# A change to a kernel

A Trainium2 kernel in raw Bass. Each change is traced through the code before it is run; then its result is given, and at the end why.

## The inputs

From the reference program:

~~~python
D_MODEL = 1024
BATCH = 1
SEQ = 2048
DEPTH = 1
CHUNK = 64
N_MEM = 256
ROPE_THETA = 10000.0
EPS = 1e-6
NEG = -1e30
SWA_HEADS = 8
SWA_KV_HEADS = 2
SWA_GROUP = SWA_HEADS // SWA_KV_HEADS
SWA_HEAD_DIM = 64
SWA_WINDOW = 128
SWA_WIN_CHUNKS = SWA_WINDOW // CHUNK
MLA_HEADS = 4
MLA_Q_RANK = 192
MLA_KV_RANK = 128
MLA_NOPE_DIM = 64
MLA_ROPE_DIM = 32
MLA_QK_DIM = MLA_NOPE_DIM + MLA_ROPE_DIM
MLA_V_DIM = 64
MLA_QBLOCK = 128
MEM_HEADS = 4
MEM_HEAD_DIM = 64
COL_SWA_Q = SWA_HEADS * SWA_HEAD_DIM
COL_SWA_K = SWA_KV_HEADS * SWA_HEAD_DIM
COL_SWA_V = SWA_KV_HEADS * SWA_HEAD_DIM
COL_MLA_Q = MLA_Q_RANK
COL_MLA_KV = MLA_KV_RANK
COL_MLA_KR = MLA_ROPE_DIM
COL_MEM_Q = MEM_HEADS * MEM_HEAD_DIM
COL_SIZES = (COL_SWA_Q, COL_SWA_K, COL_SWA_V, COL_MLA_Q, COL_MLA_KV, COL_MLA_KR, COL_MEM_Q)
D_IN = sum(COL_SIZES)
SPLIT_POINTS = tuple(int(v) for v in np.cumsum(COL_SIZES)[:-1])
D_FF = 4 * D_MODEL
kernel_name = "hybrid_swa_mla_memxattn_block"
def setup_inputs(seed: int = 0) -> dict:
    key = jax.random.key(seed)
    ks = jax.random.split(key, 24)
    f32 = jnp.float32
    def w(k, shape, fan_in):
        return jax.random.normal(k, shape, f32) * (fan_in ** -0.5)
    def gain(k, shape):
        return 1.0 + 0.02 * jax.random.normal(k, shape, f32)
    L = DEPTH
    return {
        "x": jax.random.normal(ks[0], (BATCH, SEQ, D_MODEL), f32),
        "mem": jax.random.normal(ks[1], (BATCH, N_MEM, D_MODEL), f32),
        "g_attn": gain(ks[2], (L, D_MODEL)),
        "w_in": w(ks[3], (L, D_MODEL, D_IN), D_MODEL),
        "swa_q_norm": gain(ks[4], (L, SWA_HEAD_DIM)),
        "swa_k_norm": gain(ks[5], (L, SWA_HEAD_DIM)),
        "swa_sinks": 0.5 * jax.random.normal(ks[6], (L, SWA_HEADS), f32),
        "mla_q_a_norm": gain(ks[7], (L, MLA_Q_RANK)),
        "mla_w_uq": w(ks[8], (L, MLA_Q_RANK, MLA_HEADS * MLA_QK_DIM), MLA_Q_RANK),
        "mla_kv_a_norm": gain(ks[9], (L, MLA_KV_RANK)),
        "mla_w_ukv": w(ks[10], (L, MLA_KV_RANK, MLA_HEADS * (MLA_NOPE_DIM + MLA_V_DIM)), MLA_KV_RANK),
        "mla_q_norm": gain(ks[11], (L, MLA_QK_DIM)),
        "mla_k_norm": gain(ks[12], (L, MLA_QK_DIM)),
        "mem_norm": gain(ks[13], (L, D_MODEL)),
        "mem_w_kv": w(ks[14], (L, D_MODEL, 2 * MEM_HEADS * MEM_HEAD_DIM), D_MODEL),
        "mem_q_norm": gain(ks[15], (L, MEM_HEAD_DIM)),
        "mem_k_norm": gain(ks[16], (L, MEM_HEAD_DIM)),
        "w_o": w(ks[17], (L, MIX_WIDTH, D_MODEL), MIX_WIDTH),
        "g_ffn": gain(ks[18], (L, D_MODEL)),
        "w_ff1": w(ks[19], (L, D_MODEL, D_FF), D_MODEL),
        "w_ff2": w(ks[20], (L, D_FF, D_MODEL), D_FF),
    }
def setup_inputs(seed=0):
    import zlib
    import numpy as np
    out = dict(_drawn_inputs(seed))
    spreads = {}
    factors = {'g_attn': 8.0,
     'swa_q_norm': 8.0,
     'swa_k_norm': 8.0,
     'swa_sinks': 8.0,
     'mla_q_a_norm': 8.0,
     'mla_kv_a_norm': 8.0,
     'mla_q_norm': 8.0,
     'mla_k_norm': 8.0,
     'mem_norm': 8.0,
     'mem_q_norm': 8.0,
     'mem_k_norm': 8.0,
     'g_ffn': 9.482}
    for name, (base, spread) in spreads.items():
        noise = np.random.default_rng([zlib.crc32(name.encode()), seed]).standard_normal(out[name].shape)
        drawn = base * np.exp(spread * noise) if base else spread * noise
        out[name] = __import__('jax').numpy.asarray(drawn.astype(out[name].dtype))
    for name, factor in factors.items():
        out[name] = (out[name] * factor).astype(out[name].dtype)
    return out
~~~

## The kernel

This version passes the check below. Parts that the changes do not touch are left out, as marked.

~~~python
from contextlib import ExitStack
import numpy as np
import concourse.bass as bass
from concourse import mybir
ALU = mybir.AluOpType
ACT = mybir.ActivationFunctionType
AX = mybir.AxisListType
F32 = mybir.dt.float32
F32R = mybir.dt.float32r
P = 128
SEQ, DM, FF = 2048, 1024, 4096
NMEM = 256
KD = DM // P
NT = SEQ // P
CHUNK = 64
EPS = 1e-6
THETA = 10000.0
SH, SKV, SD = 8, 2, 64
SG = SH // SKV
LH, LQR, LKR, LN, LR, LV = 4, 192, 128, 64, 32, 64
LD = LN + LR
MH, MD = 4, 64
# ... lines 23 to 26 left out
C_KR = C_KVA + LKR
C_MQ = C_KR + LR
DIN = C_MQ + MH * MD
CUTS = [(0, C_K), (C_K, C_KVA), (C_KVA, DIN)]
HP = SH // 2
MP = MH // 2
LC = LH * LD // P
# ... lines 34 to 54 left out
def wait(eng, sem, value, alone=True):
    if not isinstance(value, int) or value > 0:
        eng.wait_ge(sem, value)
    if alone and not isinstance(value, int) and eng.engine in ALONE:
        eng.sem_inc(ALONE[eng.engine], 1)
class Chain:
    def __init__(self, eng, sem, n, per_tile):
        self.eng, self.sem, self.n, self.per, self.k = eng, sem, n, per_tile, 0
    def add(self, ins):
        ins.then_inc(self.sem, 1)
        self.k += 1
# ... lines 66 to 70 left out
    def end(self):
# ... lines 72 to 77 left out
def products(pe, out, parts, st=None, first=True, last=True):
    n = len(parts) * 3
    j = 0
    for l_hi, l_lo, r_hi, r_lo in parts:
        for a, b in ((l_hi, r_hi), (l_hi, r_lo), (l_lo, r_hi)):
            ins = pe.matmul(out, a, b, start=(first and j == 0), stop=(last and j == n - 1))
            j += 1
    if st is not None:
        st.add(ins)
    return ins
def over_heads(ap, n):
    return ap.rearrange("p (a d) -> p a d", a=1).broadcast_to([ap.shape[0], n, ap.shape[1]])
def over_width(ap, d):
    return ap.rearrange("p (n a) -> p n a", a=1).broadcast_to([ap.shape[0], ap.shape[1], d])
UQ = 512
QT = UQ // P
CW = 512
RQ, RL = 5, 3
KP, KR, VR = 3, 3, 4
def rings(nc, ctx, base):
    R = dict(at=base)
# ... lines 99 to 138 stand in the diff
NE = 4
def early_visits(nc, ctx, A, S, R, x_at):
    def at(name, shape, off, dt=F32):
        return nc.alloc_sbuf_tensor_at(f"e_{name}", shape, dt, offset=off)
    sems = []
    def sem(name):
        sems.append(nc.alloc_semaphore(f"e_{name}"))
        return sems[-1]
    KB, HC = 1024, DM // 2
    w_at, m_at = R["at"], R["at"] + 32 * KB
    w_hi, w_lo = at("w_hi", [P, KD // 2, DM], w_at, F32R), at("w_lo", [P, KD // 2, DM], w_at + 16 * KB, F32R)
    m_hi = [at(f"m_hi{b}", [P, HP, P], m_at + 2 * KB * b, F32R) for b in range(2)]
    m_lo = [at(f"m_lo{b}", [P, HP, P], m_at + 4 * KB + 2 * KB * b, F32R) for b in range(2)]
    raw = [at(f"raw{k}", [P, DM], x_at + 4 * KB * k) for k in range(HP)]
    x2 = [at(f"x2{v}", [P, DM], x_at + 4 * KB * v) for v in range(NE)]
    swa = [at(f"swa{b}", [P, HP, P], o) for b, o in enumerate((x_at + 16 * KB, (nc.sbuf_usable_end - 2 * KB) // 32 * 32))]
    raw_loaded, swa_loaded = [sem(f"raw_loaded{k}") for k in range(HP)], [sem(f"swa_loaded{b}") for b in range(2)]
    w_hi_done, w_lo_dve, w_lo_pool = sem("w_hi_done"), sem("w_lo_dve"), sem("w_lo_pool")
    m_hi_done, m_lo_dve, m_lo_pool = sem("m_hi_done"), sem("m_lo_dve"), sem("m_lo_pool")
    y_made, added = sem("y_made"), sem("added")
# ... lines 159 to 164 stand in the diff
        else:
            eng.wait_ge(w_lo_pool, 1)
# ... lines 167 to 169 left out
    def load_swa(sp, v):
        if v >= 2:
            m_split_wait(sp, v - 2)
# ... lines 173 to 217 left out
    def add(dve, bank, v, a):
        dve.wait_ge(y_made, 2 * v + a + 1)
        dve.wait_ge(x_loaded[v], 16)
        part = x2[v][:, a * HC:(a + 1) * HC]
        dve.tensor_tensor(part, bank, part, ALU.add).then_inc(added, 1)
    def all_stored(eng):
        eng.wait_ge(stored, 16 * NE)
    return dict(w_hi=w_hi, w_lo=w_lo, load_raw=load_raw, load_swa=load_swa, load_x=load_x, store=store, split_w_hi=split_w_hi,
# ... lines 226 to 232 stand in the diff
    def over(name, shape, offset, dt=F32):
        return nc.alloc_sbuf_tensor_at("m_" + name, shape, dt, offset=offset)
    KB = 1024
    rows = [over("rows0", [P, DM], at["nrm"]), over("rows1", [P, DM], at["lh"])]
    w_raw, in_raw = over("w_raw", [P, KD, KVW], at["l_hi"]), over("in_raw", [P, KD, DIN], W["lo_at"])
    w_hi, w_lo = over("w_hi", [P, KD, KVW], at["mo"], F32R), over("w_lo", [P, KD, KVW], at["l_hi"], F32R)
    mT_hi = [xT_hi1, over("T_hi", [P, KD, P], at["proj"], F32R)]
# ... lines 240 to 246 stand in the diff
    stat = [sb(f"m_stat{b}", [P, 8]) for b in range(NMT)]
    half, junk = sb("m_half", [P, 8]), at["junk"]
    pT, pM, pK = banks
# ... lines 250 to 258 left out
    k_turned, k_hi_done, k_lo_done = sem("mem_k_turned"), sem("mem_k_hi_done"), sem("mem_k_lo_done")
    v_hi_done, ones_made, v_lo_done = sem("mem_v_hi_done"), sem("mem_ones_made"), sem("mem_v_lo_done")
    in_loaded = [sem(f"in_loaded{k}") for k in range(KD)]
    in_hi_done, in_lo_done = sem("in_hi_done"), sem("in_lo_done")
    stored = sem("mem_stored")
    def sync(sp):
# ... lines 265 to 277 left out
        for e, n in enumerate(("mem_k_norm", "mem_q_norm")):
            sp.dma_start(k_gain[:, e, :], A[n][0:1, :].broadcast_to([P, MD])).then_inc(k_gain_loaded, 16)
    def sync_stores(sp):
# ... lines 281 to 289 stand in the diff
        pool.wait_ge(half_made, 1)
    def gpsimd_means(pool):
        for b in range(NMT):
            pool.wait_ge(squared, b + 1)
            pool.tensor_scalar(stat[b][:, 0:1], stat[b][:, 0:1], 1.0 / DM, EPS, ALU.mult, ALU.add).then_inc(averaged, 1)
            pool.wait_ge(averaged, b + 1)
            pool.tensor_tensor(stat[b][:, 0:1], stat[b][:, 0:1], half[:, 0:1], ALU.pow).then_inc(rms, 1)
        for b in range(NMT):
            pool.wait_ge(k_summed, b + 1)
            pool.tensor_scalar(stat[b][:, 4:8], stat[b][:, 4:8], 1.0 / MD, EPS, ALU.mult, ALU.add).then_inc(k_averaged, 1)
            pool.wait_ge(k_averaged, b + 1)
            pool.tensor_tensor(stat[b][:, 4:8], stat[b][:, 4:8], half[:, 0:4], ALU.pow).then_inc(k_rms, 1)
# ... lines 302 to 332 left out
    def vector(dve):
# ... lines 334 to 336 left out
        for k in range(KD):
            dve.wait_ge(w_hi_done, k + 1)
            dve.scalar_tensor_tensor(out=w_lo[:, k, :], in0=w_raw[:, k, :], scalar=g_mem[:, k:k + 1],
                                     in1=w_hi[:, k, :].bitcast(F32), op0=ALU.mult, op1=ALU.subtract).then_inc(w_lo_done, 1)
    def vector_weights(dve):
        for k in range(KD):
            dve.wait_ge(in_hi_done, k + 1)
            dve.scalar_tensor_tensor(out=W["in_lo"][:, k, :], in0=in_raw[:, k, :], scalar=g_col[:, k:k + 1],
                                     in1=W["in_hi"][:, k, :].bitcast(F32), op0=ALU.mult, op1=ALU.subtract).then_inc(in_lo_done, 1)
        dve.wait_ge(k_gain_loaded, 32)
        dve.tensor_tensor(k_gain[:, 0, :], k_gain[:, 0, :], k_gain[:, 1, :], ALU.mult).then_inc(gain_made, 1)
        for b in range(NMT):
            dve.wait_ge(k_squared, b + 1)
            dve.tensor_reduce(stat[b][:, 4:8], sq[b][:, :].rearrange("p (h d) -> p h d", d=MD), AX.X, ALU.add).then_inc(k_summed, 1)
# ... lines 351 to 356 stand in the diff
        for b in range(NMT):
            dve.wait_ge(k_rms, b + 1)
            dve.tensor_tensor(kn[b][:, :, :], kv[:, b, 0:MH * MD].rearrange("p (h d) -> p h d", d=MD),
                              over_width(stat[b][:, 4:8], MD), ALU.mult).then_inc(k_scaled, 1)
        dve.wait_ge(gain_made, 1)
        for b in range(NMT):
            dve.wait_ge(k_scaled, b + 1)
            dve.tensor_tensor(kn[b][:, :, :], kn[b][:, :, :], over_heads(k_gain[:, 0, :], MH), ALU.mult).then_inc(k_normed, 1)
# ... lines 365 to 371 stand in the diff
            pe.wait_ge(rows_loaded[b], 16)
            for k in range(KD):
                ins = pe.transpose(pT[b][:, k, :], rows[b][:, k * P:(k + 1) * P], ident[:, :])
            ins.then_inc(rows_turned, 1)
        pe.wait_ge(mT_lo_done, 1)
    def tensor_products(pe):
        for b in range(NMT):
            pe.wait_ge(mT_lo_done, b + 1)
            for k in range(KD):
                if b == 0:
                    pe.wait_ge(w_lo_done, k + 1)
                ins = products(pe, pM[b], [(mT_hi[b][:, k, :], mT_lo[b][:, k, :], w_hi[:, k, :], w_lo[:, k, :])],
                               first=k == 0, last=k == KD - 1)
            ins.then_inc(made, 1)
    def tensor_keys(pe):
        for b in range(NMT):
            pe.wait_ge(k_normed, b + 1)
            for h in range(MH):
                ins = pe.transpose(pK[b][:, h, :], kn[b][:, h, :], ident[:, :])
            ins.then_inc(k_turned, 1)
# ... lines 392 to 398 stand in the diff
                scalar_keys=scalar_keys, vector=vector, vector_weights=vector_weights, vector_keys=vector_keys, tensor=tensor,
                tensor_products=tensor_products, tensor_keys=tensor_keys, weights_ready=weights_ready,
                stores_done=stores_done, keys_read=keys_read)
def front(nc, ctx, ident, A, S, W, R, X, E):
# ... lines 403 to 410 left out
    sems = list(E["sems"])
    with ExitStack() as c:
        def sb(name, shape, dt=F32):
            return c.enter_context(nc.sbuf_tensor("p_" + name, shape, dt))
        def ps(name, shape):
            return c.enter_context(nc.psum_tensor("p_" + name, shape, F32))
        def sem(name):
            sems.append(nc.alloc_semaphore("p_" + name))
            return sems[-1]
# ... lines 420 to 426 left out
        at["proj"] = nc.sbuf_base
        proj = sb("proj", [P, DIN])
        sq = sb("sq", [P, DIN])
# ... lines 430 to 436 stand in the diff
        sq_lq = sb("sq_lq", [P, LH, LD])
        at["lh"] = nc.sbuf_base
        lh = sb("lh", [P, 2, LH, LD])
# ... lines 440 to 442 left out
        m_hi, m_lo = sb("m_hi", [P, MP, P], F32R), sb("m_lo", [P, MP, P], F32R)
        sb("m_room", [P, 2 * MP, P])
# ... lines 445 to 450 left out
        l_hi = [sb(f"l_hi{j}", [P, LC, P], F32R) for j in range(2)]
# ... lines 452 to 456 left out
        k_hi = [sb(f"k_hi{b}", [P, SKV, 3, CHUNK], F32R) for b in range(2)]
        k_lo = [sb(f"k_lo{b}", [P, SKV, 3, CHUNK], F32R) for b in range(2)]
# ... lines 459 to 471 left out
        stat = sb("stat", [P, 16])
# ... lines 473 to 480 left out
        last_hi, last_lo = ([nc.alloc_sbuf_tensor_at(f"p_last_{x}{j}", [P, LC, P], F32R, offset=at["proj"] + (2 * j + e) * 2048)
                             for j in range(2)] for e, x in enumerate(("hi", "lo")))
# ... lines 483 to 512 left out
        scored, w_dve, exp_done, scaled = sem("scored"), sem("w_dve"), sem("exp_done"), sem("scaled")
        p_turned, p_hi_done, p_lo_done = sem("p_turned"), sem("p_hi_done"), sem("p_lo_done")
        weighed, out_made = sem("weighed"), sem("out_made")
        m_stored, lv_stored, l_stored, mo_stored = (R["front_" + n] for n in ("m_stored", "lv_stored", "l_stored", "mo_stored"))
        def steps(eng, body, drain, prepare=None, between=None):
# ... lines 518 to 538 left out
        with nc.Block() as block:
            @block.sync
            def _(sp):
                def span(t):
                    return bass.ds(t.n * P, P)
# ... lines 544 to 576 left out
                def store_mix(t):
                    wait(sp, out_made, (t.n + 1) * 2)
# ... lines 579 to 587 stand in the diff
                        sp.dma_start(dst[0].rearrange("c p t -> p c t")[:, :, span(t)], hi[j][:, :, :].bitcast(F32)).then_inc(l_stored[j], 16)
                        wait(sp, l_lo_done, t.n * 2 + 1 + j)
                        sp.dma_start(dst[1].rearrange("c p t -> p c t")[:, :, span(t)], lo[j][:, :, :].bitcast(F32)).then_inc(l_stored[j], 16)
# ... lines 591 to 651 left out
            def _(pool):
# ... lines 653 to 705 left out
                def scale_probs(t):
                    wait(pool, w_dve, (t.n + 1) * W_DVE)
                    pool.tensor_tensor(prob[:, :, 0:KEYS], prob[:, :, 0:KEYS], over_width(sums[:, :], KEYS), ALU.mult).then_inc(scaled, 1)
                def value_lows(t):
                    wait(pool, lv_hi_done, t.n + 1)
                    wait(pool, l_act, t.n * L_ACT + 3)
                    pool.tensor_tensor(lv[:, :, 1, 0:LV], lkv[:, :, LN:], lv[:, :, 0, 0:LV].bitcast(F32), ALU.subtract).then_inc(lv_lo_done, 1)
                def latent_roots(t, st):
                    wait(pool, l_dve, t.n * L_DVE + 3)
                    flat = stat_l[:, :, :].rearrange("p a h -> p (a h)")
                    st.link(pool.tensor_scalar(flat, flat, 1.0 / LD, EPS, ALU.mult, ALU.add))
                    st.link(pool.tensor_tensor(flat, flat, consts[:, 16:16 + 2 * LH], ALU.pow))
                def latent_gains(t, st):
                    wait(pool, l_dve, t.n * L_DVE + 6)
                    st.link(pool.tensor_tensor(lh[:, :, :, :], lh[:, :, :, :],
# ... lines 721 to 729 stand in the diff
                    E["split_w_lo"](pool, 3)
                    head_gains(tc, n)
# ... lines 732 to 753 stand in the diff
                        st = Chain(pool, n_pool, t.n, N_POOL)
                        head_roots(t, st)
# ... lines 756 to 758 left out
                    if live(t, NT):
                        wait(pool, x_squared, t.n + 1)
                        pool.tensor_scalar(stat_x[t.b][:, 1:2], stat_x[t.b][:, 0:1], 1.0 / DM, EPS, ALU.mult, ALU.add).then_inc(x_rms, 1)
# ... lines 762 to 984 left out
            def _(dve):
# ... lines 986 to 1015 left out
                def key_lows(t, st, after):
# ... lines 1017 to 1019 left out
                    st.add(dve.tensor_tensor(k_lo[1 - t.b][0:SD, :, 2, :], src[:, :, 1, :], k_hi[1 - t.b][0:SD, :, 2, :].bitcast(F32), ALU.subtract))
                def prob_low(t):
                    wait(dve, p_hi_done, t.n + 1)
                    dve.tensor_tensor(p_lo[:, :, :], pD[:, :].rearrange("p (n q) -> p n q", n=2), p_hi[:, :, :].bitcast(F32),
                                      ALU.subtract).then_inc(p_lo_done, 1)
                def norm_heads(t, n):
                    wait(dve, n_pool, t.n * N_POOL + 2)
                    heads = proj[:, 0:C_V].rearrange("p (h d) -> p h d", d=SD)
# ... lines 1028 to 1035 stand in the diff
                    if first(t):
                        dve.tensor_reduce(tops[:, 0:HP], src[:, 0:HP, 0:CHUNK], AX.X, ALU.max).then_inc(first_tops, 1)
# ... lines 1038 to 1205 left out
            def _(pe):
# ... lines 1207 to 1220 left out
                def up(t, j):
                    k, e = j // 3, j % 3
                    hi, lo = (uq_hi[:, k, :], uq_lo[:, k, :]) if k < 2 else (ukv_hi[:, :], ukv_lo[:, :])
# ... lines 1224 to 1229 left out
                def score(t):
                    wait(pe, h_dve, (t.n + 1) * H_DVE)
                    wait(pe, h_act, (t.n + 1) * H_ACT)
                    for b in range(NB8):
# ... lines 1234 to 1240 left out
                        if b == NB8 - 1:
                            ins.then_inc(scored, 1)
                        up(t, b)
                    up(t, 8)
                def weigh(t):
                    wait(pe, p_lo_done, t.n + 1)
                    wait(pe, v_split, (t.n + 1) * V_POOL)
                    for n in range(2):
                        v = (v_mix if n == 0 else v_own)[t.b]
                        for g in range(SKV):
                            cols, feat = slice(g * SG * CHUNK, (g + 1) * SG * CHUNK), slice(g * SD, (g + 1) * SD)
                            ins = products(pe, pD[0:SD, n * SH * CHUNK + cols.start:n * SH * CHUNK + cols.stop],
                                           [(v[:, 0, feat], v[:, 1, feat], p_hi[:, n, cols], p_lo[:, n, cols])])
                    ins.then_inc(weighed, 1)
                def turn_mem(t, out):
# ... lines 1256 to 1262 stand in the diff
                        ins = pe.transpose(out[:, c * P:(c + 1) * P], lh[:, e, :, :].rearrange("p h d -> p (h d)")[:, c * P:(c + 1) * P], ident[:, :])
                    ins.then_inc(l_turned, 1)
                def turn_lat(t, out):
                    wait(pe, lat_made, 2 * (t.n + 1))
                    for a in range(3):
                        ins = pe.transpose(out[:, a * P:(a + 1) * P], lat[:, a, :], ident[:, :])
# ... lines 1269 to 1387 left out
KH = KD // 2
# ... lines 1389 to 1402 left out
def mlp(nc, ctx, F, A, S, out, bank):
# ... lines 1404 to 1407 left out
    def at(name, shape, off, dt=F32):
        return nc.alloc_sbuf_tensor_at(f"f_{name}", shape, dt, offset=base + off)
    def sem(name):
        return ctx.enter_context(nc.semaphore(f"f_{name}"))
    KB = 1024
# ... lines 1413 to 1450 left out
    stored = [sem(f"stored{b}") for b in range(2)]
# ... lines 1452 to 1478 left out
    Q1, Q2, Q6, Q7, Q4, Q5, Q3 = range(NOPS)
# ... lines 1480 to 1895 left out
    T.update(sync=sync, gpsimd=gpsimd, scalar=scalar, vector=vector, tensor=tensor)
    return T
def attend_and_project(nc, ctx, ident, F, A, S, R, E, banks, M):
    NU = SEQ // UQ
    VD = 64
    LAG, GAP = 4, 4
    LOWEST = -3.0e38
    R32, RP, RS = 4, 5, 2
    HC = DM // 2
    RX, RW = 4, 3
    TB = 32
# ... lines 1907 to 1910 left out
        heads.append(dict(D=MD, causal=False, x="mem", v="v_mem", h=h, out=(2 + h // 2, h % 2)))
        heads.append(dict(D=LD, causal=True, x="mla", v="v", h=h, out=(h // 2, h % 2)))
    units, steps, chunks, pieces = [], [], [], []
    for u in range(NU):
        for hd in heads:
# ... lines 1916 to 1924 left out
            for ch in range(number):
                for q in range(QT):
                    keys = (QT * u + q + 1) * P if hd["causal"] else NMEM
# ... lines 1928 to 1939 left out
    at = {}
# ... lines 1941 to 1946 left out
        U = chunks[n][0]
# ... lines 1948 to 1951 left out
        U = chunks[n][0]
# ... lines 1953 to 1955 left out
    for U, x in enumerate(units):
# ... lines 1957 to 1962 left out
        end = end_of(U) + LAG
# ... lines 1964 to 1981 left out
    RAMP = -6
    visits, portion_slot = [], []
    LOCAL_OF = (range(NE, 8), range(8, 11), range(11, 13), range(13, NT), ())
    for u in range(NU + 1):
# ... lines 1986 to 1993 left out
        lo, n = first_slot[u] if u else RAMP, 2 * (len(local) + len(other))
        hi = first_slot[u + 1]
# ... lines 1996 to 2020 left out
    for v, (t, part) in enumerate(visits):
# ... lines 2022 to 2073 left out
    KB = 1024
    room = dict(at=R["at"] - F["base"])
    def sb(name, shape, dt=F32, at=None):
        if at is None:
            at = room["at"]
            room["at"] += -(-int(np.prod(shape[1:])) // 8) * 32
        return nc.alloc_sbuf_tensor_at(f"a_{name}", shape, dt, offset=F["base"] + at)
    def sem(name):
        return ctx.enter_context(nc.semaphore(f"a_{name}"))
    kp_hi, k_hi, k_lo, vals, q_hi, q_lo = (R[x] for x in ("kp_hi", "k_hi", "k_lo", "vals", "q_hi", "q_lo"))
# ... lines 2084 to 2097 left out
    m_hi = [sb(f"m_hi{b}", [P, KH, P], F32R, at=(100, 102, 88)[b] * KB) for b in range(3)]
    m_lo = [sb(f"m_lo{b}", [P, KH, P], F32R, at=(104, 106, 90)[b] * KB) for b in range(3)]
# ... lines 2100 to 2107 left out
    half_ = sb("half", [P, 1], at=206 * KB + 64)
    stat = sb("stat", [P, 4], at=206 * KB + 96)
# ... lines 2110 to 2116 stand in the diff
    qk_done, exp_done, pv_done = sem("qk_done"), sem("exp_done"), sem("pv_done")
    hi_act, hi_dve, lo_done = sem("hi_act"), sem("hi_dve"), sem("lo_done")
# ... lines 2119 to 2148 left out
    def sync(sp):
        for done in (*R["front_l_stored"], R["front_m_stored"]):
            sp.wait_ge(done, 32 * NT)
        sp.wait_ge(R["front_lv_stored"], 16 * NT)
        for done in R["front_mo_stored"]:
            sp.wait_ge(done, 16 * NT // 2)
        E["all_stored"](sp)
        with nc.allow_non_contiguous_dma(reason="one gain per feature"):
            sp.dma_start(g_col[:, :], A["g_ffn"][0].rearrange("(k p) -> p k", p=P)).then_inc(g_loaded, 16)
        for s in slots:
            for n in of("kp_load", s):
# ... lines 2160 to 2182 stand in the diff
                sp.wait_ge(pv_done, piece_last[n - VR] + 1)
                sp.dma_start(vals[:, b, 0:w // P, :, :].bitcast(F32).rearrange("p t e d -> p (t e d)"),
                             S[hd["v"]][:, hd["h"], j * T:j * T + w // P, :, :].rearrange("p t e d -> p (t e d)")).then_inc(v_loaded[b], 16)
# ... lines 2186 to 2193 left out
            for v in of("x_load", s):
                t, part = visits[v]
# ... lines 2196 to 2204 left out
            for v in of("x2_store", s):
                t, part = visits[v]
# ... lines 2207 to 2238 left out
    def gpsimd(pool):
# ... lines 2240 to 2255 left out
        for s in slots:
            if 0 <= s < N:
                c0 = steps[s][2]
# ... lines 2259 to 2270 left out
            for t in of("h_store", s):
                if t % 2:
                    own, prev, done = hT[1], hT[0], t // 2 * 4
# ... lines 2274 to 2291 left out
    def scalar(ac):
        ac.preload_act_table(ACT.Exp)
        for s in slots:
            if 0 <= s < N:
                U, k, c0, d0 = steps[s]
# ... lines 2297 to 2299 left out
                dst, src = prob[s % R32], pS[s % RS]
                ac.wait_ge(qk_done, s + 1)
                hi_wait(ac, s - R32)
                wait(ac, lo_done, s + 1 - R32)
                if d0 >= 0:
                    if c0 < d0:
                        ac.activation(dst[:, c0:d0], zeros[:, 0:d0 - c0], ACT.Copy)
                    ac.activation(dst[CHUNK:, d0:d0 + CHUNK], zeros[CHUNK:, 0:CHUNK], ACT.Copy)
                    ac.activation(dst[0:CHUNK, d0:], src[0:CHUNK, d0:], ACT.Exp, scale=scale)
                    ac.activation(dst[CHUNK:, d0 + CHUNK:], src[CHUNK:, d0 + CHUNK:], ACT.Exp, scale=scale).then_inc(exp_done, 1)
                else:
                    ac.activation(dst[:, :], src[:, :], ACT.Exp, scale=scale).then_inc(exp_done, 1)
                if on_act[s]:
                    wait(ac, pv_done, s + 1 - RP)
                    ac.activation(p_hi[s % RP][:, :], src[:, :], ACT.Exp, scale=scale).then_inc(hi_act, 1)
# ... lines 2315 to 2321 stand in the diff
            for U in of("stage", s):
                wait(ac, pv_done, end_of(U))
                tile, half = units[U]["hd"]["out"]
                u, g, r = units[U]["u"], U // 4, U % 4
                if u >= 2:
                    ac.wait_ge(m_lo_done, visit_of[QT * (u - 1) - 1, 1] + 1)
# ... lines 2328 to 2333 left out
            for v, ks in of("m_split", s):
                t, part = visits[v]
# ... lines 2336 to 2368 left out
    def vector(dve):
# ... lines 2370 to 2386 left out
            dve.tensor_reduce(neg_max[:, :, 0], part_max[:, :, 0 if units[U]["hd"]["causal"] else 1:chunks[last][2] + 2], AX.X, ALU.max, negate=True
                              ).then_inc(reduced, 1)
# ... lines 2389 to 2391 left out
        def cast(r):
            c0 = steps[r][2]
# ... lines 2394 to 2396 left out
        def scale(g, i):
            part = mixed[g // 2 % 2][:, (2 if i == 0 else 0) + g % 2, :]
# ... lines 2399 to 2403 left out
        def split_m(v, ks):
            t, part = visits[v]
# ... lines 2406 to 2408 left out
        def add(v, a):
            dve.wait_ge(y_made, 2 * v + a + 1)
            dve.wait_ge(x_loaded[v % RX], 16 * (v // RX + 1))
            half = x2[v % RX][:, a * HC:(a + 1) * HC]
            dve.tensor_tensor(half, y_bank(v, a)[:, :], half, ALU.add).then_inc(added, 1)
# ... lines 2414 to 2424 left out
        for s in slots:
# ... lines 2426 to 2445 left out
            for g, i in of("invert", s):
                part = slice(i * P, (i + 1) * P)
# ... lines 2448 to 2461 left out
            for j in of("t_split", s):
                dve.wait_ge(F["t_hi_done"], j + 1)
                dve.tensor_tensor(F["t_lo"][j][:, :, :], F["t_raw"][j][:, :, :], F["t_hi"][j][:, :, :].bitcast(F32), ALU.subtract
                                  ).then_inc(F["t_lo_done"], 1)
# ... lines 2466 to 2481 stand in the diff
            if 0 <= s < N:
                U, k, c0, d0 = steps[s]
                D, n = units[U]["hd"]["D"], piece_at(U, k)
                if s == units[U]["start"]:
                    pe.wait_ge(row_done, U + 1)
                    pe.wait_ge(ql_loaded[U % RL], 16 * (U // RL + 1))
                if s == piece_first[n]:
                    pe.wait_ge(k_loaded[n % KR], 32 * (n // KR + 1))
                wait(pe, exp_done, s + 1 - RS)
                if s >= RS and on_act[s - RS]:
                    hi_wait(pe, s - RS)
# ... lines 2493 to 2502 stand in the diff
            if 0 <= r < N:
                U, k, c0, d0 = steps[r]
# ... lines 2505 to 2513 left out
            for v, a, k in of("portion", s):
                b, part = m_of(v), visits[v][1]
# ... lines 2516 to 2570 left out
def hybrid_block(nc, x, mem, g_attn, w_in, swa_q_norm, swa_k_norm, swa_sinks, mla_q_a_norm, mla_w_uq,
                 mla_kv_a_norm, mla_w_ukv, mla_q_norm, mla_k_norm, mem_norm, mem_w_kv, mem_q_norm,
                 mem_k_norm, w_o, g_ffn, w_ff1, w_ff2, rope, out):
    A = dict(x=x, mem=mem, g_attn=g_attn, w_in=w_in, swa_q_norm=swa_q_norm, swa_k_norm=swa_k_norm,
# ... lines 2575 to 2577 left out
             w_ff1=w_ff1, w_ff2=w_ff2, rope=rope)
    def dram(name, shape, dt=F32):
# ... lines 2580 to 2586 stand in the diff
        x2=dram("x2", [SEQ, DM]), x_local=dram("x_local", [SEQ, DM]), hop=dram("hop", [2, NOPS, P, KH, ROWS_BLK]),
        aop=dram("aop", [NOPS, HF // P, P, 2 * ROWS_BLK]))
    with ExitStack() as ctx:
        alone = ctx.enter_context(nc.semaphore("alone"))
        for e in (nc.gpsimd, nc.sync, nc.tensor):
            ALONE[e.engine] = alone
        ident = ctx.enter_context(nc.sbuf_tensor("ident", [P, P], F32))
        R = rings(nc, ctx, nc.sbuf_base)
        with ExitStack() as c:
            W = dict(in_hi=c.enter_context(nc.sbuf_tensor("w_in_hi", [P, KD, DIN], F32R)), lo_at=nc.sbuf_base,
                     in_lo=c.enter_context(nc.sbuf_tensor("w_in_lo", [P, KD, DIN], F32R)))
            E = early_visits(nc, ctx, A, S, R, nc.sbuf_base)
            X = dict(x=[c.enter_context(nc.sbuf_tensor(f"p_x{b}", [P, DM], F32)) for b in range(2)],
                     loaded=[ctx.enter_context(nc.semaphore(f"p_x_loaded{b}")) for b in range(2)])
            front(nc, ctx, ident, A, S, W, R, X, E)
        with ExitStack() as c:
# ... lines 2603 to 2613 left out
            banks = [c.enter_context(nc.psum_tensor(f"bank{b}", [P, 512], F32)) for b in range(8)]
# ... lines 2615 to 2642 left out
def kernel(**inputs):
# ... lines 2644 to 2647 left out
    for name, a in [(n, inputs[n]) for n in INPUTS] + [("rope", rope_table())]:
        a = np.ascontiguousarray(a)
        arrays[f"in_{name}"] = a
        args.append(nc.dram_tensor(f"in_{name}", a.shape, mybir.dt.from_np(a.dtype), kind="ExternalInput").ap())
# ... lines 2652 to 2655 left out
~~~

## The check

Each version is built for the chip and then run in the instruction-level simulator with its race detector on. The run must end, and the outputs must be finite and agree with the reference within bounds. A version can fail by a data race, a semaphore race, a deadlock, NaN or inf, wrong values, a read of memory that it has not written, or a refusal by the build. The simulator fills memory that was never written with NaN and refuses most reads of bytes that still belong to an earlier tile.

## Change 1, to the kernel above

~~~diff
--- before.py
+++ after.py
@@ -99,40 +99,52 @@
     def sb(name, shape):
         R[name] = nc.alloc_sbuf_tensor_at(f"a_{name}", shape, F32R, offset=R["at"])
         R["at"] += 4 * int(np.prod(shape[1:]))
-    sb("kp_hi", [LD + 1, KP, CW])
-    sb("k_hi", [LD + 1, KR, CW])
+    sb("kp_hi", [LD, KP, CW])
+    sb("k_hi", [P, KR, CW])
     sb("k_lo", [LD + 1, KR, CW])
     sb("vals", [P, VR, CW // P, 2, VW])
     sb("q_hi", [LD + 1, RQ, UQ])
-    sb("q_lo", [LD + 1, RL, UQ])
+    sb("q_lo", [P, RL, UQ])
     for name, n in (("kp", KP), ("k", KR), ("v", VR), ("q", RQ), ("ql", RL)):
         R[name + "_loaded"] = [ctx.enter_context(nc.semaphore(f"a_{name}_loaded{b}")) for b in range(n)]
     R["front_m_stored"], R["front_lv_stored"] = (ctx.enter_context(nc.semaphore(f"p_{n}_stored")) for n in ("m", "lv"))
     for n in ("l", "mo"):
         R[f"front_{n}_stored"] = [ctx.enter_context(nc.semaphore(f"p_{n}_stored{b}")) for b in range(2)]
-    R["q_filled"], R["k_filled"] = (ctx.enter_context(nc.semaphore(f"a_{x}_filled")) for x in "qk")
+    R["k_filled"] = ctx.enter_context(nc.semaphore("a_k_filled"))
     return R
-def queries(S, x, part, h):
+def queries(S, x, h):
     if x == "mem":
-        return S["q_mem"][part, h % 2, :, h // 2, :]
-    return S["q_mla"][part].rearrange("c p t -> (c p) t")[h * LD:(h + 1) * LD, :]
-def keys_of(S, x, part, h):
+        return S["q_mem"][0, :, h % 2, h // 2, :]
+    return S["q_mla"][0].rearrange("c p t -> (c p) t")[h * LD:(h + 1) * LD, :]
+def queries_low(S, x, h):
     if x == "mem":
-        return S["k_mem"][part, :, h, :]
-    return S["k_mla"][part].rearrange("c p t -> (c p) t")[h * LD:(h + 1) * LD, :]
+        return S["q_mem"][:, :, h % 2, h // 2, :].rearrange("a d t -> (a d) t")
+    return S["q_mla"][1].rearrange("c p t -> (c p) t")[h * LD:(h + 1) * LD, :]
+def keys_for_max(S, x, h):
+    if x == "mem":
+        return S["k_mem"][0, :, h, :]
+    return S["k_mla"][0].rearrange("c p t -> (c p) t")[h * LD:(h + 1) * LD, :]
+def keys_high(S, x, h):
+    if x == "mem":
+        return S["k_mem"][:, :, h, :].rearrange("a d t -> (a d) t")
+    return S["k_mla"][0].rearrange("c p t -> (c p) t")[h * LD:(h + 1) * LD, :]
+def keys_low(S, x, h):
+    if x == "mem":
+        return S["k_mem_low"][:, h, :]
+    return S["k_mla"][1].rearrange("c p t -> (c p) t")[h * LD:(h + 1) * LD, :]
 def first_loads(sp, R, S):
     for n in range(max(RQ, VR)):
         x, h = ("mla", "mem")[n % 2 == 0], n // 2
         D, w = (LD, CW) if n % 2 else (MD, NMEM)
         v = S["v" if n % 2 else "v_mem"]
         if n < KP:
-            sp.dma_start(R["kp_hi"][1:D + 1, n, 0:w].bitcast(F32), keys_of(S, x, 0, h)[:, 0:w]).then_inc(R["kp_loaded"][n], 16)
-        sp.dma_start(R["q_hi"][1:D + 1, n, :].bitcast(F32), queries(S, x, 0, h)[:, 0:UQ]).then_inc(R["q_loaded"][n], 16)
+            sp.dma_start(R["kp_hi"][0:D, n, 0:w].bitcast(F32), keys_for_max(S, x, h)[:, 0:w]).then_inc(R["kp_loaded"][n], 16)
+        sp.dma_start(R["q_hi"][0:D, n, :].bitcast(F32), queries(S, x, h)[:, 0:UQ]).then_inc(R["q_loaded"][n], 16)
         if n < RL:
-            sp.dma_start(R["q_lo"][1:D + 1, n, :].bitcast(F32), queries(S, x, 1, h)[:, 0:UQ]).then_inc(R["ql_loaded"][n], 16)
+            sp.dma_start(R["q_lo"][0:2 * D if x == "mem" else D, n, :].bitcast(F32), queries_low(S, x, h)[:, 0:UQ]).then_inc(R["ql_loaded"][n], 16)
         if n < KR:
-            for e, dst in enumerate((R["k_hi"], R["k_lo"])):
-                sp.dma_start(dst[1:D + 1, n, 0:w].bitcast(F32), keys_of(S, x, e, h)[:, 0:w]).then_inc(R["k_loaded"][n], 16)
+            sp.dma_start(R["k_hi"][0:2 * D if x == "mem" else D, n, 0:w].bitcast(F32), keys_high(S, x, h)[:, 0:w]).then_inc(R["k_loaded"][n], 16)
+            sp.dma_start(R["k_lo"][0:D + 1 if x == "mem" else D, n, 0:w].bitcast(F32), keys_low(S, x, h)[:, 0:w]).then_inc(R["k_loaded"][n], 16)
         if n < VR:
             sp.dma_start(R["vals"][:, n, 0:w // P, :, :].bitcast(F32).rearrange("p t e d -> p (t e d)"),
                          v[:, h, 0:w // P, :, :].rearrange("p t e d -> p (t e d)")).then_inc(R["v_loaded"][n], 16)
@@ -159,6 +171,8 @@
     x_loaded, stored = [sem(f"x_loaded{v}") for v in range(NE)], ctx.enter_context(nc.semaphore("e_stored"))
     def m_split_wait(eng, v):
         eng.wait_ge(m_lo_pool if v % 2 else m_lo_dve, v // 2 + 1)
+    def m_low_made(eng, v):
+        m_split_wait(eng, v)
     def w_split_wait(eng, k):
         if k < 3:
             eng.wait_ge(w_lo_dve, k + 1)
@@ -226,7 +240,7 @@
                 split_w_lo=lambda eng, k: split_w_lo(eng, k, w_lo_dve if k < 3 else w_lo_pool), split_m_hi=split_m_hi,
                 split_m_lo=lambda eng, v: split_m_lo(eng, v, m_lo_pool if v % 2 else m_lo_dve), half=half, add=add,
                 first_highs=first_highs, first_lows=first_lows,
-                all_stored=all_stored, sems=sems, end=m_at)
+                all_stored=all_stored, m_low_made=m_low_made, sems=sems, end=m_at)
 def opening(nc, c, sb, sem, ident, A, S, W, x, x_loaded, at, xT_hi1, xT_lo1, banks):
     NMT = NMEM // P
     KVW = 2 * MH * MD
@@ -240,7 +254,7 @@
     mT_lo = [xT_lo1, over("T_lo", [P, KD, P], at["proj"] + 4 * KB, F32R)]
     kv = over("kv", [P, NMT, KVW], at["nrm"])
     v_out = over("v_out", [P, MH, NMT, 2, VW], at["l_hi"], F32R)
-    k_hi, k_lo = (over(f"k_{n}", [MD, MH, NMEM], at["l_hi"] + (8 + 4 * b) * KB, F32R) for b, n in enumerate(("hi", "lo")))
+    k_hi, k_lo = (over(f"k_{n}", [MD + b, MH, NMEM], at["l_hi"] + (8 + 4 * b) * KB, F32R) for b, n in enumerate(("hi", "lo")))
     kn = [over(f"kn{b}", [P, MH, MD], at["mo"] + KB * b) for b in range(NMT)]
     sq = [over(f"sq{b}", [P, MH * MD], at["mo"] + KB * (2 + b)) for b in range(NMT)]
     g_mem, g_col, k_gain = sb("g_mem", [P, KD]), sb("g_col", [P, KD]), sb("k_gain", [P, 2, MD])
@@ -281,9 +295,11 @@
         sp.wait_ge(v_lo_done, 1)
         sp.dma_start(S["v_mem"], v_out[:, :, :, :, :].bitcast(F32)).then_inc(stored, 16)
         sp.wait_ge(k_hi_done, NMT)
-        sp.dma_start(S["k_mem"][0, 0:MD], k_hi[:, :, :].bitcast(F32)).then_inc(stored, 16)
+        for copy in range(2):
+            sp.dma_start(S["k_mem"][copy], k_hi[:, :, :].bitcast(F32)).then_inc(stored, 16)
         sp.wait_ge(k_lo_done, NMT)
-        sp.dma_start(S["k_mem"][1, 0:MD], k_lo[:, :, :].bitcast(F32)).then_inc(stored, 16)
+        sp.wait_ge(ones_made, 3)
+        sp.dma_start(S["k_mem_low"], k_lo[:, :, :].bitcast(F32)).then_inc(stored, 16)
     def gpsimd(pool):
         make_identity(pool, ident, ident_made)
         pool.memset(half[:, :], -0.5).then_inc(half_made, 1)
@@ -351,6 +367,7 @@
         dve.wait_ge(v_hi_done, 1)
         for e in range(2):
             dve.memset(v_out[:, :, :, e, MD:].bitcast(F32), 1.0 - e).then_inc(ones_made, 1)
+        dve.memset(k_lo[MD:MD + 1, :, :].bitcast(F32), 1.0).then_inc(ones_made, 1)
         dve.wait_ge(ones_made, 2)
         dve.tensor_tensor(v_out[:, :, :, 1, 0:MD], kv[:, :, MH * MD:].rearrange("p b (h d) -> p h b d", d=MD),
                           v_out[:, :, :, 0, 0:MD].bitcast(F32), ALU.subtract).then_inc(v_lo_done, 1)
@@ -365,7 +382,7 @@
     def vector_keys(dve):
         for b in range(NMT):
             dve.wait_ge(k_hi_done, b + 1)
-            dve.tensor_tensor(k_lo[:, :, b * P:(b + 1) * P], pK[b], k_hi[:, :, b * P:(b + 1) * P].bitcast(F32), ALU.subtract).then_inc(k_lo_done, 1)
+            dve.tensor_tensor(k_lo[0:MD, :, b * P:(b + 1) * P], pK[b], k_hi[:, :, b * P:(b + 1) * P].bitcast(F32), ALU.subtract).then_inc(k_lo_done, 1)
     def tensor(pe):
         pe.wait_ge(ident_made, 2)
         for b in range(NMT):
@@ -392,7 +409,7 @@
     def weights_ready(pe, k):
         pe.wait_ge(in_lo_done, k + 1)
     def stores_done(eng):
-        eng.wait_ge(stored, 48)
+        eng.wait_ge(stored, 64)
     def keys_read(pe):
         pe.wait_ge(k_lo_done, NMT)
     return dict(sync=sync, sync_stores=sync_stores, gpsimd=gpsimd, gpsimd_means=gpsimd_means, scalar=scalar, scalar_weights=scalar_weights,
@@ -430,7 +447,7 @@
         at["nrm"] = nc.sbuf_base
         nrm = sb("nrm", [P, SH + SKV, SD])
         turned = sb("turned", [P, SH + SKV, SD])
-        mem_q = sb("mem_q", [P, MH, MD])
+        mem_q = sb("mem_q", [P, MP, MD, 2])
         lat = sb("lat", [P, 3, P])
         lq = sb("lq", [P, LH, LD])
         lkv = sb("lkv", [P, LH, LN + LV])
@@ -579,9 +596,9 @@
                     sp.dma_start(S["mix"][:, :, span(t)], mo[t.b][:, :, :]).then_inc(mo_stored[t.b], 16)
                 def store_m(t):
                     wait(sp, m_hi_done, t.n + 1)
-                    sp.dma_start(S["q_mem"][0].rearrange("e d k t -> (e d) k t")[:, :, span(t)], m_hi[:, :, :].bitcast(F32)).then_inc(m_stored, 16)
+                    sp.dma_start(S["q_mem"][0].rearrange("d e k t -> (d e) k t")[:, :, span(t)], m_hi[:, :, :].bitcast(F32)).then_inc(m_stored, 16)
                     wait(sp, m_lo_done, t.n + 1)
-                    sp.dma_start(S["q_mem"][1].rearrange("e d k t -> (e d) k t")[:, :, span(t)], m_lo[:, :, :].bitcast(F32)).then_inc(m_stored, 16)
+                    sp.dma_start(S["q_mem"][1].rearrange("d e k t -> (d e) k t")[:, :, span(t)], m_lo[:, :, :].bitcast(F32)).then_inc(m_stored, 16)
                 def store_l(t, hi, lo):
                     for j, dst in enumerate((S["q_mla"], S["k_mla"])):
                         wait(sp, l_hi_done, t.n * 2 + 1 + j)
@@ -721,9 +738,9 @@
                                                g_lat[:, :, :].rearrange("p a (b d) -> p a b d", b=1)
                                                .broadcast_to([P, 2, LH, LD]), ALU.mult))
                     st.end()
-                def constant_rows(n):
-                    name, value, done = (("kp_hi", 0.0, "k"), ("q_hi", 0.0, "q"), ("k_hi", 1.0, "k"), ("k_lo", 0.0, "q"), ("q_lo", 0.0, "q"))[n]
-                    pool.memset(R[name][0:1, :, :].bitcast(F32), value).then_inc(R[done + "_filled"], 1)
+                def constant_row():
+                    pool.memset(R["k_lo"][LD:LD + 1, :, :].bitcast(F32), 1.0).then_inc(R["k_filled"], 1)
+                    pool.wait_ge(R["k_filled"], 1)
                 def drain(ta, tb, tc):
                     n = Chain(pool, n_pool, tc.n, N_POOL)
                     head_roots(tc, n)
@@ -732,22 +749,19 @@
                     value_lows(tb)
                     E["split_m_lo"](pool, 1)
                     pool.wait_ge(projected, NT * B_PE)
-                    constant_rows(0)
+                    E["m_low_made"](pool, 1)
+                    constant_row()
                     split_values(tc)
                     scale_probs(tb)
                     l = Chain(pool, l_pool, tb.n, L_POOL)
                     latent_roots(tb, l)
-                    constant_rows(1)
                     latent_gains(tb, l)
                     E["split_m_lo"](pool, 3)
-                    constant_rows(2)
                     l = Chain(pool, l_pool, tc.n, L_POOL)
                     latent_roots(tc, l)
                     scale_probs(tc)
                     value_lows(tc)
                     latent_gains(tc, l)
-                    for k in range(3, 5):
-                        constant_rows(k)
                 def body(i, s):
                     t = tile_at(i, s - 1)
                     if live(t, NT):
@@ -1028,8 +1042,9 @@
                     wait(dve, r_turned, t.n * R_PE)
                     n.add(dve.tensor_tensor(nrm[:, :, :], heads, over_width(stat[:, 0:10], SD), ALU.mult))
                     wait(dve, m_turned, t.n)
-                    n.add(dve.tensor_tensor(mem_q[:, :, :], proj[:, C_MQ:].rearrange("p (h d) -> p h d", d=MD),
-                                            over_width(stat[:, 10:14], MD), ALU.mult))
+                    n.add(dve.tensor_tensor(mem_q[:, :, :, :].rearrange("p k d e -> p k e d"),
+                                            proj[:, C_MQ:].rearrange("p (k e d) -> p k e d", e=2, d=MD),
+                                            over_width(stat[:, 10:14], MD).rearrange("p (k e) d -> p k e d", e=2), ALU.mult))
                 def row_max(t, w):
                     wait(dve, scored, t.n + 1)
                     src = pG[:, :].rearrange("p (b k) -> p b k", k=KEYS)
@@ -1256,7 +1271,7 @@
                     wait(pe, n_dve, t.n * N_DVE + 8)
                     wait(pe, l_act, (t.n - 1) * L_ACT + 2)
                     for k in range(MP):
-                        ins = pe.transpose(out[:, k * P:(k + 1) * P], mem_q[:, 2 * k:2 * k + 2, :].rearrange("p h d -> p (h d)"), ident[:, :])
+                        ins = pe.transpose(out[:, k * P:(k + 1) * P], mem_q[:, k, :, :].rearrange("p d e -> p (d e)"), ident[:, :])
                     ins.then_inc(m_turned, 1)
                 def turn_latents(t, e, out):
                     for c in range(LC):
@@ -2110,7 +2125,7 @@
     pA, pS, pO = banks[0:2], banks[2:4], banks[4:6]
     pX, pY = banks[6][:, :].rearrange("p (k q) -> p k q", q=P), banks[7]
     const_made = sem("const_made")
-    q_filled, k_filled = R["q_filled"], R["k_filled"]
+    k_filled = R["k_filled"]
     kp_loaded, k_loaded, v_loaded, q_loaded, ql_loaded = (R[x + "_loaded"] for x in ("kp", "k", "v", "q", "ql"))
     scored, max_done = sem("scored"), sem("max_done")
     reduced, neg_done, row_turned, row_done = sem("reduced"), sem("neg_done"), sem("row_turned"), sem("row_done")
@@ -2160,23 +2175,24 @@
                 U, j, w = pieces[n]
                 hd, b = units[U]["hd"], n % KP
                 sp.wait_ge(scored, chunk_last[n - KP] + 1)
-                sp.dma_start(kp_hi[1:hd["D"] + 1, b, 0:w].bitcast(F32), keys_of(S, hd["x"], 0, hd["h"])[:, j * CW:j * CW + w]).then_inc(kp_loaded[b], 16)
+                sp.dma_start(kp_hi[0:hd["D"], b, 0:w].bitcast(F32), keys_for_max(S, hd["x"], hd["h"])[:, j * CW:j * CW + w]).then_inc(kp_loaded[b], 16)
             for U in of("q_load", s):
                 hd, b = units[U]["hd"], U % RQ
                 D, c_ = hd["D"], cols(units[U]["u"])
                 sp.wait_ge(qk_done, end_of(U - RQ))
-                sp.dma_start(q_hi[1:D + 1, b, :].bitcast(F32), queries(S, hd["x"], 0, hd["h"])[:, c_]).then_inc(q_loaded[b], 16)
+                sp.dma_start(q_hi[0:D, b, :].bitcast(F32), queries(S, hd["x"], hd["h"])[:, c_]).then_inc(q_loaded[b], 16)
             for U in of("ql_load", s):
                 hd, b = units[U]["hd"], U % RL
                 D, c_ = hd["D"], cols(units[U]["u"])
                 sp.wait_ge(qk_done, end_of(U - RL))
-                sp.dma_start(q_lo[1:D + 1, b, :].bitcast(F32), queries(S, hd["x"], 1, hd["h"])[:, c_]).then_inc(ql_loaded[b], 16)
+                sp.dma_start(q_lo[0:D if hd["causal"] else 2 * D, b, :].bitcast(F32), queries_low(S, hd["x"], hd["h"])[:, c_]).then_inc(ql_loaded[b], 16)
             for n in of("k_load", s):
                 U, j, w = pieces[n]
                 hd, b = units[U]["hd"], n % KR
                 sp.wait_ge(qk_done, piece_last[n - KR] + 1)
-                for e, k in enumerate((k_hi, k_lo)):
-                    sp.dma_start(k[1:hd["D"] + 1, b, 0:w].bitcast(F32), keys_of(S, hd["x"], e, hd["h"])[:, j * CW:j * CW + w]).then_inc(k_loaded[b], 16)
+                D, keys = hd["D"], slice(j * CW, j * CW + w)
+                sp.dma_start(k_hi[0:D if hd["causal"] else 2 * D, b, 0:w].bitcast(F32), keys_high(S, hd["x"], hd["h"])[:, keys]).then_inc(k_loaded[b], 16)
+                sp.dma_start(k_lo[0:D if hd["causal"] else D + 1, b, 0:w].bitcast(F32), keys_low(S, hd["x"], hd["h"])[:, keys]).then_inc(k_loaded[b], 16)
             for n in of("v_load", s):
                 U, j, w = pieces[n]
                 hd, b, T = units[U]["hd"], n % VR, CW // P
@@ -2315,7 +2331,8 @@
             for U in of("turn", s):
                 ac.wait_ge(row_turned, U + 1)
                 ac.wait_ge(q_loaded[U % RQ], 16 * (U // RQ + 1))
-                row = q_hi[0:1, U % RQ, :].rearrange("a (q b i) -> a q b i", q=QT, i=TB)
+                D = units[U]["hd"]["D"]
+                row = q_hi[D:D + 1, U % RQ, :].rearrange("a (q b i) -> a q b i", q=QT, i=TB)
                 for b in range(P // TB):
                     ins = ac.activation(row[:, :, b, :], neg_row[U % 2][b * TB:b * TB + 1, :, :], ACT.Copy)
                 ins.then_inc(row_done, 1)
@@ -2466,16 +2483,14 @@
             for j in of("w_split", s):
                 M["split_w1_lo"](dve, first_unit, j)
     def tensor(pe):
-        pe.wait_ge(q_filled, 1)
-        pe.wait_ge(k_filled, 1)
         def chunk_scores(n):
             U, q, ch, w = chunks[n]
             D, w, b = units[U]["hd"]["D"], max(w, 256), chunk_piece[n] % KP
             pe.wait_ge(q_loaded[U % RQ], 16 * (U // RQ + 1))
             pe.wait_ge(kp_loaded[b], 16 * (chunk_piece[n] // KP + 1))
             wait(pe, max_done, n - 1)
-            pe.matmul(pA[n % 2][:, 0:w], q_hi[0:D + 1, U % RQ, q * P:(q + 1) * P],
-                      kp_hi[0:D + 1, b, 0:w], start=True, stop=True).then_inc(scored, 1)
+            pe.matmul(pA[n % 2][:, 0:w], q_hi[0:D, U % RQ, q * P:(q + 1) * P],
+                      kp_hi[0:D, b, 0:w], start=True, stop=True).then_inc(scored, 1)
         for s in slots:
             for n in of("chunk", s)[0::2]:
                 chunk_scores(n)
@@ -2493,10 +2508,14 @@
                 keys = slice(k % (CW // P) * P, (k % (CW // P) + 1) * P)
                 kh, kl, qh, ql = k_hi[:, n % KR, :], k_lo[:, n % KR, :], q_hi[:, U % RQ, :], q_lo[:, U % RL, :]
                 if s == 0:
-                    pe.wait_ge(k_filled, 2)
-                    pe.wait_ge(q_filled, 3)
-                products(pe, pS[s % RS][:, c0:], [(kh[0:D + 1, keys], kl[0:D + 1, keys], qh[0:D + 1, c0:], ql[0:D + 1, c0:])]
-                         ).then_inc(qk_done, 1)
+                    pe.wait_ge(k_filled, 1)
+                if units[U]["hd"]["causal"]:
+                    pe.matmul(pS[s % RS][:, c0:], kh[0:D, keys], qh[0:D, c0:], start=True, stop=False)
+                    pe.matmul(pS[s % RS][:, c0:], kl[0:D + 1, keys], qh[0:D + 1, c0:], start=False, stop=False)
+                    pe.matmul(pS[s % RS][:, c0:], kh[0:D, keys], ql[0:D, c0:], start=False, stop=True).then_inc(qk_done, 1)
+                else:
+                    pe.matmul(pS[s % RS][:, :], kl[0:D + 1, keys], qh[0:D + 1, :], start=True, stop=False)
+                    pe.matmul(pS[s % RS][:, :], kh[0:2 * D, keys], ql[0:2 * D, :], start=False, stop=True).then_inc(qk_done, 1)
             for n in of("chunk", s)[1::2]:
                 chunk_scores(n)
             r = s - LAG
@@ -2580,7 +2599,7 @@
         return nc.dram_tensor(f"s_{name}", shape, dt, kind="Internal").ap()
     S = dict(
         mix=dram("mix", [P, HP, SEQ]),
-        q_mem=dram("q_mem", [2, 2, MD, MP, SEQ]), k_mem=dram("k_mem", [2, MD, MH, NMEM]),
+        q_mem=dram("q_mem", [2, MD, 2, MP, SEQ]), k_mem=dram("k_mem", [2, MD, MH, NMEM]), k_mem_low=dram("k_mem_low", [MD + 1, MH, NMEM]),
         v_mem=dram("v_mem", [P, MH, NMEM // P, 2, VW]),
         q_mla=dram("q_mla", [2, LC, P, SEQ]), k_mla=dram("k_mla", [2, LC, P, SEQ]),
         v=dram("v", [P, LH, NT, 2, VW]),
~~~

### Trace

1. Hunks in order.
- `rings`: `kp_hi` becomes [96,3,512], `k_hi` and `q_lo` become [128,..], `k_lo` and `q_hi` stay at 97 rows. `q_filled` goes. New accessors replace `keys_of`, and `first_loads` starts at row 0.
- `early_visits`: `m_low_made` is added and exported.
- `opening`: its `k_lo` gets 65 rows. Three key stores replace two, with a wait `ones_made` 3. A third memset is added, `vector_keys` writes `k_lo[0:MD]`, and `stores_done` goes 48 to 64.
- `front`: `mem_q` becomes [P,2,64,2], `q_mem` is stored as (d e), five constant rows become one, and `norm_heads` and `turn_mem` are re-indexed.
- `attend_and_project`: loads start at row 0, the negated maximum goes to row D, products become three or two matmuls, and the starting waits go.
- DRAM: `q_mem` becomes [2,64,2,2,2048], and `k_mem_low` [65,4,256] is new.

2. Ring space. `R["at"]` advances by `shape[1:]` only, and every `shape[1:]` is unchanged, so no offset moves. The rings start at `nc.sbuf_base`, the same base as `w_in_hi`, which already spans 128 partitions. Rows 97 to 127 of `k_hi` and `q_lo` therefore overlay `w_in_hi` columns, as the lower rows do.

3. Algebra for mla, D=96. The three matmuls are `kh[0:96]·qh[0:96]`, `kl[0:97]·qh[0:97]` and `kh[0:96]·ql[0:96]`. Row 96 of `k_lo` is 1.0 and row 96 of `q_hi` is the negated maximum, so that term enters once. Flags are start, middle, stop over the same `pS[s % RS][:, c0:]`. The sum equals the old `products` with its constant row.

4. Algebra for mem, D=64. `kl[0:65]·qh[0:65]` gives low·high plus the maximum. `kh[0:128]·ql[0:128]` uses `k_mem[:, :, h, :]` as (a d), both copies the high part, against `q_mem[:, :, e, k, :]`, high in rows 0–63 and low in 64–127. That is high·high plus high·low. The (a d) merge needs stride a = 64 × stride d: `q_mem` has d stride 2·2·2048 and a stride 64 times that; `k_mem` has 1024 and 65536. Both merge.

5. Does the new head order agree end to end? `norm_heads` reads `"p (k e d)"`, head 2k+e, times stat 10:14 split `(k e)`, and writes `mem_q[p,k,d,e]`. `turn_mem` flattens (d e), so partition 2d+e. `store_m` writes `"d e k t -> (d e) k t"`. Readers use `h % 2, h // 2`, which is e, k. The query gain is folded into `k_gain`, applied to the keys by d, so no gain in the printed lines meets the new order. The DVE operand has three free dims (k, e, d), as many as `v_out[:, :, :, 1, 0:MD]` against `"p h b d"` in `vector_weights`.

6. Ones row of mla. `constant_row` memsets `k_lo[96:97]` on GpSimd, one partition at quadrant start 96. It follows `pool.wait_ge(projected, NT * B_PE)`, so PE is done with `w_in_hi` there. Does `m_low_made(pool, 1)` hang? It waits `m_lo_pool >= 1`, which `E["split_m_lo"](pool, 1)`, issued just before, increments. `k_filled` gets one increment; GpSimd and PE both wait for 1, and PE does so at s == 0 before any read of `kl`. No load touches row 96: mla writes `0:D` = 0–95, mem 0–64.

7. Ones row of mem. Slots of `k_lo` are shared, so an mla load overwrites row 64 with data. Each mem load brings 65 rows back from `k_mem_low`, including the ones, at width 256. An mla load in turn rewrites rows 0–95 over the columns it reads. No stale row remains.

8. Where do the bytes of `k_mem_low` row 64 come from? `dve.memset(k_lo[MD:MD + 1])` lies at `l_hi`+12 KiB, over `w_lo` chunks 6 and 7, which PE reads until the second block's last product. The memset follows `wait_ge(v_hi_done, 1)`. The high values are written into `v_out`, also over `w_lo`, and a single `v_lo` op reads both blocks of them after that one count, so the increment comes after both blocks of `kv`, hence after both `made`. The ScalarE lines are not printed, but this single count carries the ordering. PE is finished.

9. `ones_made` now reaches 3 while `dve.wait_ge(ones_made, 2)` stays. All three increments come from DVE memsets, and the Trainium skill's PSUM page calls that queue strict FIFO, so the second count belongs to the second memset. `v_lo` touches neither `k_lo` nor the ones columns. The store waits `k_lo_done` 2 and `ones_made` 3, covering both writers of its 65 rows.

10. Store count: v_mem 16, two `k_mem` copies 32, `k_mem_low` 16, total 64, equal to `stores_done`. A later front tile that reuses partition 64 of that region must wait for this; the call sites are left out, though the same function guards rows 0–63 of the same columns.

11. Negated maximum row. ACT writes `q_hi[D:D+1]` at partition 64 or 96, legal quadrant starts, after `q_loaded[U % RQ]`. With RQ = 5 a slot alternates kinds: U=0 mem writes row 64, and U=5 mla loads rows 0–95 after `qk_done` of U=0, itself after `row_done`. At U=10 mem loads rows 0–63, then ACT rewrites row 64, which PE read at U=5 before that `qk_done`. Could `chunk_scores` collide with ACT? It now reads `0:D` only, disjoint from row D.

12. Removed waits. `q_filled` 1 and 3, and `k_filled` at 1 and 2, guarded constant rows that no longer exist. `kp_hi` and `q_hi[0:D]` are guarded by `kp_loaded` and `q_loaded`; `q_lo` by `ql_loaded`; `k_hi` and `k_lo` by `k_loaded` at 32 per piece, with two loads of 16 each.

13. Unwritten reads: mem reads `ql[0:128]` over 512 columns, loaded `0:2*D` in full; `kh[0:128, keys]` stays within the 256 loaded columns. Row 96 of `q_hi` is read only after ACT writes it. PSUM: each group has one start into one bank, and PE still waits `exp_done` on that buffer.

14. Weighing: no fault found. The riskiest new access is the memset of `k_lo` row 64 over `w_lo`, closed by `dve.wait_ge(v_hi_done, 1)` and, for the store, `sp.wait_ge(ones_made, 3)`. What remains open is unseen callers, such as a leftover `q_filled` or a front write to partition 64 before the stores end. The forecast is a pass.

Verdict before the run: it passes the check (chance of passing: 82 in 100).

### Result

The version passed the check. It also gave the right result on a Trainium2 chip.

## Why change 1 passed

A near version failed with a data race:

~~~text
RaceCondition: Serialization hazard (Pool instruction with Q7 core 6 writing SBUF partitions 96-111 then Pool instruction with Q7 core 0 writing SBUF partitions 96-111): the earlier instruction is Pool instruction #259 and engine Pool is only synchronized with Pool instructions through #257 when the current instruction issues; two Q7 cores both reading, or both writing, the same 16 SBUF partitions at the same time can corrupt data and hang the Pool engine (seen on trn2 hardware). Make the Pool engine wait for the earlier instruction's completion before it issues the current one.
Earlier instruction:
[cut]
~~~

From that version to this one:

~~~diff
--- before.py
+++ after.py
@@ -172,4 +172,6 @@
     def m_split_wait(eng, v):
         eng.wait_ge(m_lo_pool if v % 2 else m_lo_dve, v // 2 + 1)
+    def m_low_made(eng, v):
+        m_split_wait(eng, v)
     def w_split_wait(eng, k):
         if k < 3:
@@ -239,5 +241,5 @@
                 split_m_lo=lambda eng, v: split_m_lo(eng, v, m_lo_pool if v % 2 else m_lo_dve), half=half, add=add,
                 first_highs=first_highs, first_lows=first_lows,
-                all_stored=all_stored, sems=sems, end=m_at)
+                all_stored=all_stored, m_low_made=m_low_made, sems=sems, end=m_at)
 def opening(nc, c, sb, sem, ident, A, S, W, x, x_loaded, at, xT_hi1, xT_lo1, banks):
     NMT = NMEM // P
@@ -739,4 +741,5 @@
                 def constant_row():
                     pool.memset(R["k_lo"][LD:LD + 1, :, :].bitcast(F32), 1.0).then_inc(R["k_filled"], 1)
+                    pool.wait_ge(R["k_filled"], 1)
                 def drain(ta, tb, tc):
                     n = Chain(pool, n_pool, tc.n, N_POOL)
@@ -747,4 +750,5 @@
                     E["split_m_lo"](pool, 1)
                     pool.wait_ge(projected, NT * B_PE)
+                    E["m_low_made"](pool, 1)
                     constant_row()
                     split_values(tc)
~~~

The place most likely to break was `constant_row()`. It memsets `R["k_lo"][LD:LD + 1, :, :]`, one partition at start 96. Q7 cores are counted from the operand's start partition, so core 0 works on partitions 96–111. A Pool instruction starting at partition 0 serves 96–111 with core 6. Program order does not order Pool's cores against each other; the GPSIMD page asks for a wait on the producer's semaphore, and the message states the same for two cores writing the same 16 partitions.

The near version lacked both waits. Its message has core 6 writing 96–111, then core 0 writing 96–111, with Pool synchronized only through #257 and the earlier instruction being #259. Likely #259 is the full-height `E["split_m_lo"](pool, 1)` and the later one the memset; the message's instruction text is cut.

Here `E["m_low_made"](pool, 1)` waits `m_lo_pool >= 1` before the memset, and `pool.wait_ge(R["k_filled"], 1)` holds back the following `split_values(tc)`. The kernel before the change memset row `0:1`, where core 0 serves 0–15 in both instructions, so the same cores met.

The trace in hindsight. The forecast was right, but the trace did not name the riskiest access. Step 6 names both added waits, yet treats `m_low_made` only as a possible hang and checks `k_filled` by its counts; the core shift from start 96 is missing. Step 14 puts the risk elsewhere: "The riskiest new access is the memset of `k_lo` row 64 over `w_lo`"; the near version's run shows it was the Pool memset at partition 96. The recounts hold: 64 for the stores, 32 per key piece, 3 for `ones_made`. Step 8 rested on left-out ScalarE lines, and step 10 on left-out call sites. The pass settles in the simulator the doubts about leftover `q_filled` users and early front writes; the chip run gave the right result.

To carry over. When a change moves a Pool operand to another start partition, recompute which Q7 core serves each 16 partitions, and look for a completion wait between it and the neighbouring Pool instructions on those partitions.
